# Matmul-scale-add kernel: one semaphore per transfer, mover and vector loops unrolled, rows grouped by 16, new transfer order

A Trainium2 kernel in Tile, reviewed for correctness before it was run.

## The reference

~~~python
import numpy as np
def setup_inputs():
    batch, m, k, n = 16, 512, 1024, 768
    return {
        "x": np.random.randn(batch, m, k).astype(np.float32),
        "weight": np.random.randn(k, n).astype(np.float32),
        "scale": np.float32(0.1),
        "add_value": np.random.randn(batch, m, n).astype(np.float32),
    }
def reference(x: np.ndarray, weight: np.ndarray, scale: float,
              add_value: np.ndarray) -> np.ndarray:
    return (scale * np.matmul(x, weight) + add_value).astype(np.float32)
import numpy as _np_drawn
_drawn = setup_inputs
def setup_inputs():
    _np_drawn.random.seed(67363958)
    return _drawn()
~~~

## The kernel before

This version passed the check below.

~~~python
from contextlib import ExitStack
import concourse.bass as bass
import concourse.tile as tile
from concourse import mybir
from concourse._compat import with_exitstack
P = 128
G = 8
X_SLOTS = 16
A_SLOTS = 32
CUT = 512
MM_BUFS = 4
XT_TILES = 4
VA_BUFS = 2
MOVE = 4
AHEAD = 4
STREAM = [
    ("x", 0, 4), ("w", 0, 4), ("w", 4, 4), ("x", 4, 4), ("a", 0, 8),
    ("x", 8, 4), ("x", 12, 4), ("a", 8, 8), ("x", 16, 8), ("a", 16, 8), ("x", 24, 8),
    ("a", 24, 8), ("x", 32, 8), ("m", 0, 4), ("o", 0, 8), ("o", 8, 8), ("a", 32, 8), ("x", 40, 4),
    ("x", 44, 4), ("a", 40, 8), ("x", 48, 8), ("o", 16, 8), ("o", 24, 8), ("a", 48, 4), ("a", 52, 4),
    ("x", 56, 4), ("x", 60, 4), ("a", 56, 8), ("o", 32, 8), ("o", 40, 8), ("o", 48, 8),
]
LAST = (56, 8)
MARKS = [15, 8, 7, 1]
@with_exitstack
def tile_matmul_scale_add_kernel(
    ctx: ExitStack,
    tc: tile.TileContext,
    x: bass.AP,
    weight: bass.AP,
    scale: float,
    add_value: bass.AP,
    out: bass.AP,
):
    nc = tc.nc
    bf16 = mybir.dt.bfloat16
    fp32 = mybir.dt.float32
    x_f = x.flatten_outer_dims()
    add_f = add_value.flatten_outer_dims()
    out_f = out.flatten_outer_dims()
    M, K = x_f.shape
    _, N = weight.shape
    T = M // P
    KC = K // (2 * P)
    KJ = 2 * KC
    x_v = x_f.rearrange("(g p t) k -> p g t k", p=P, t=G)
    add_v = add_f.rearrange("(g p t) n -> p g t n", p=P, t=G)
    out_v = out_f.rearrange("(g p t) n -> p g t n", p=P, t=G)
    w_v = weight.rearrange("(c p r) n -> p c (r n)", p=P, r=2)
    def rows(view, s, n):
        assert s // G == (s + n - 1) // G
        return view[:, s // G, s % G:s % G + n, :]
    const = ctx.enter_context(tc.tile_pool(name="const", bufs=1))
    psum = ctx.enter_context(
        tc.tile_pool(name="psum", bufs=1, space=bass.MemoryType.PSUM))
    xs = const.tile([P, X_SLOTS, K], fp32, name="xs")
    ao = const.tile([P, A_SLOTS, N], fp32, name="ao")
    w_bf = const.tile([P, KJ, N], bf16, name="w_bf")
    va = [const.tile([P, MOVE * KC, 4, 64], bf16, name=f"va{i}") for i in range(VA_BUFS)]
    xt = const.tile([P, XT_TILES, KC, P], fp32, name="xt")
    mm = psum.tile([P, MM_BUFS, 1024], fp32, name="mm")
    marks = const.tile([P, len(MARKS), 16 * len(MARKS)], fp32, name="marks")
    mark = tc.alloc_semaphore("mark")
    w_sem = [tc.alloc_semaphore(f"w{i}") for i in range(2)]
    x_sem = [tc.alloc_semaphore(f"x{i}") for i in range(X_SLOTS // MOVE)]
    a_sem, a_late = (tc.alloc_semaphore(n) for n in ("a", "a_late"))
    o_sem = [tc.alloc_semaphore(f"o{i}") for i in range(2)]
    by_act, by_pool, pool_go, turned, casts, done, made = (
        tc.alloc_semaphore(name)
        for name in ("by_act", "by_pool", "pool_go", "turned", "casts", "done", "made"))
    TURNED = MOVE * VA_BUFS
    MADE = TURNED + 2 + MM_BUFS - 2
    def slot(t):
        return (t + G) % A_SLOTS
    def sync_engine(eng):
        loads, stores, known = [], [], {}
        def need(sem, value):
            if known.get(sem, 0) < value:
                eng.wait_ge(sem, value)
                known[sem] = value
        for op, s, n in STREAM:
            last = s + n - 1
            if op == "m":
                for i, k in enumerate(MARKS):
                    eng.dma_start(marks[0:k, i, 0:16 * (i + 1)],
                                  w_v[0:k, 0, 0:16 * (i + 1)]).then_inc(mark, 16)
                continue
            if op == "w":
                dst = ao[:, s:s + n, :].rearrange("p (c r) n -> p c (r n)", r=2)
                move, sem = eng.dma_start(dst, w_v[:, s // 2:(s + n) // 2, :]), w_sem[s // 4]
            elif op == "x":
                k = s % X_SLOTS
                if last >= X_SLOTS:
                    moved = 8 * (last + 1 - X_SLOTS) // MOVE
                    need(by_act, moved)
                    need(by_pool, moved)
                    if n == 2 * MOVE:
                        eng.sem_inc(x_sem[k // MOVE + 1], 16)
                move = eng.dma_start(xs[:, k:k + n, :], rows(x_v, s, n))
                sem = x_sem[k // MOVE]
            elif op == "a":
                if loads:
                    need(a_sem, 16 * len(loads))
                if slot(s) == 0:
                    need(casts, KJ)
                if s >= A_SLOTS:
                    i = next(j for j, (a, b) in enumerate(stores) if a <= s - A_SLOTS < a + b)
                    need(o_sem[i % 2], 16 * (i // 2 + 1))
                move = eng.dma_start(ao[:, slot(s):slot(s) + n, :], rows(add_v, s, n))
                if s % G:
                    sem = a_late
                else:
                    sem = a_sem
                    loads.append((s, n))
            else:
                i = len(stores)
                if i > 1:
                    need(o_sem[i % 2], 16 * (i // 2))
                need(made, MADE + last + 1)
                move = eng.dma_start(rows(out_v, s, n), ao[:, slot(s):slot(s) + n, :])
                sem = o_sem[i % 2]
                stores.append((s, n))
            move.then_inc(sem, 16)
    def mover(eng, copy, parity, count, go=None):
        if go is None:
            eng.preload_act_table(mybir.ActivationFunctionType.Copy)
        with eng.Fori(16, 16 * (T // X_SLOTS) + 1, 16) as i:
            for q in range(X_SLOTS // MOVE):
                eng.wait_ge(x_sem[q], i)
                eng.wait_ge(turned, i + (4 * q - 12) if q < 3 else i)
                if go is not None:
                    eng.sem_inc(go, 1)
                k = MOVE * q
                src = xs[:, k:k + MOVE, :].rearrange("p i (c b k) -> p (i c) b k", b=4, k=64)
                for a in (parity, parity + 2):
                    for b in range(4):
                        copy(va[q % VA_BUFS][32 * b:32 * b + 32, :, a, :],
                             src[32 * a:32 * a + 32, :, b, :]).then_inc(count, 1)
    def vector_engine(eng):
        ao_g = ao.rearrange("p (g t) n -> p g t n", t=G)
        def cast_w(s, n):
            eng.wait_ge(w_sem[s // 4], 16)
            eng.tensor_copy(w_bf[:, s:s + n, :], ao[:, s:s + n, :]).then_inc(casts, n)
        def turn(move, half, moves=None):
            if half == 0:
                eng.wait_ge(by_act, moves)
                eng.wait_ge(by_pool, moves)
            q = 2 * half * KC
            eng.transpose(
                xt[:, 2 * half:2 * half + 2, :, :].rearrange("p i c m -> p (i c m)"),
                va[move % VA_BUFS][:, q:q + 2 * KC, :, :].bitcast(fp32).rearrange("p c a k -> p (c a k)"),
            ).then_inc(turned, 2)
        def finish(pair, at, products):
            eng.wait_ge(done, products)
            a = ao_g[:, at, 2 * pair:2 * pair + 2, :]
            q = 2 * (pair % 2)
            eng.scalar_tensor_tensor(
                a, mm[:, q:q + 2, 0:N], float(scale), a,
                op0=mybir.AluOpType.mult, op1=mybir.AluOpType.add).then_inc(made, 2)
        def group(i, at, last):
            eng.wait_ge(a_sem, i)
            for p in range(4):
                if p == 2 and not last:
                    eng.wait_ge(a_late, i)
                finish(p, at, i + (4 * p - 12) if p < 3 else i)
                if p < 2 or not last:
                    turn(1 if p < 2 else 0, p % 2, i + 8 if p == 2 else i)
        cast_w(0, 4)
        cast_w(4, 4)
        turn(0, 0, 8)
        turn(0, 1)
        with eng.Fori(16, 2 * T, 16) as i:
            group(i, bass.ds((i // 16) % (A_SLOTS // G), 1), False)
        s = slot(T - G) // G
        group(2 * T, slice(s, s + 1), True)
    def tensor_engine(eng):
        eng.sem_inc(turned, TURNED)
        eng.sem_inc(made, MADE)
        eng.sem_inc(a_late, 16 * (T // G - 2))
        eng.wait_ge(casts, KJ)
        with eng.Fori(TURNED + 2, TURNED + 2 + T, XT_TILES) as i:
            for q in range(XT_TILES):
                if q % 2 == 0:
                    eng.wait_ge(turned, i + q if q else i)
                    eng.wait_ge(made, i + q if q else i)
                for j in range(KJ):
                    x2 = xt[:, q, j // 2, :].bitcast(bf16).rearrange("p (m r) -> p r m", r=2)
                    for n0, n1 in ((0, CUT), (CUT, N)):
                        m = eng.matmul(
                            mm[:, q, n0:n1], x2[:, j % 2, :], w_bf[:, j, n0:n1],
                            start=(j == 0), stop=(j == KJ - 1))
                if q % 2:
                    m.then_inc(done, 4)
        eng.wait_ge(mark, 16 * len(MARKS))
    with tc.tile_critical(no_gpsimd_drain=True):
        sync_engine(nc.sync)
        mover(nc.scalar, nc.scalar.copy, 0, by_act)
        mover(nc.gpsimd, nc.gpsimd.tensor_copy, 1, by_pool, pool_go)
        vector_engine(nc.vector)
        tensor_engine(nc.tensor)
    s, n = LAST
    nc.sync.dma_start(rows(out_v, s, n), ao[:, slot(s):slot(s) + n, :])
_INS = ['x', 'weight', 'scale', 'add_value']
_OUTS = [((16, 512, 768), 'float32')]
_NUMBERS = {'scale': 0.10000000149011612}
def kernel(**inputs):
    import numpy as _np
    import concourse.bacc as _bacc
    import concourse.tile as _tile
    from concourse import mybir as _mybir
    from concourse.bass_utils import run_bass_kernel_spmd as _run
    nc = _bacc.Bacc("TRN2", target_bir_lowering=False, num_devices=1)
    arrays, args = {}, []
    for name in _INS:
        if name in _NUMBERS:
            args.append(_NUMBERS[name])
            continue
        a = _np.ascontiguousarray(inputs[name])
        if a.dtype.kind in "iu":
            a = a.astype(_np.int64)
        arrays[f"in_{name}_dram"] = a
        args.append(nc.dram_tensor(f"in_{name}_dram", a.shape, _mybir.dt.from_np(a.dtype), kind="ExternalInput").ap())
    for i, (shape, dtype) in enumerate(_OUTS):
        dt = _mybir.dt.from_np(_np.dtype(dtype))
        args.append(nc.dram_tensor(f"out_{i}_dram", shape, dt, kind="ExternalOutput").ap())
    with _tile.TileContext(nc) as tc:
        tile_matmul_scale_add_kernel(tc, *args)
    r = _run(nc, [arrays], core_ids=[0])
    got = tuple(r.results[0][f"out_{i}_dram"] for i in range(len(_OUTS)))
    return got[0]
~~~

## The change

The rewrite replaces the shared, counted DMA semaphores with one semaphore per transfer. Each consumer looks up the transfers that carry its tiles with `carriers` and waits for exactly 16 on each. The ACT, Pool and Vector programs become straight-line code with a cache of waits already made, so transfers may have any length and order that the `STREAM` text lists. Row groups of 16 allow transfers of up to 16 tiles. The weights are staged in `ao` slots 16 to 23, so the first two add loads need no wait. The marker DMAs are dropped, and the stores issued inside the critical section are awaited explicitly at the end.

~~~diff
--- before.py
+++ after.py
@@ -3,26 +3,25 @@
 import concourse.tile as tile
 from concourse import mybir
 from concourse._compat import with_exitstack
 P = 128
-G = 8
+G = 16
 X_SLOTS = 16
 A_SLOTS = 32
+W_SLOT = 16
 CUT = 512
 MM_BUFS = 4
 XT_TILES = 4
 VA_BUFS = 2
 MOVE = 4
-AHEAD = 4
-STREAM = [
-    ("x", 0, 4), ("w", 0, 4), ("w", 4, 4), ("x", 4, 4), ("a", 0, 8),
-    ("x", 8, 4), ("x", 12, 4), ("a", 8, 8), ("x", 16, 8), ("a", 16, 8), ("x", 24, 8),
-    ("a", 24, 8), ("x", 32, 8), ("m", 0, 4), ("o", 0, 8), ("o", 8, 8), ("a", 32, 8), ("x", 40, 4),
-    ("x", 44, 4), ("a", 40, 8), ("x", 48, 8), ("o", 16, 8), ("o", 24, 8), ("a", 48, 4), ("a", 52, 4),
-    ("x", 56, 4), ("x", 60, 4), ("a", 56, 8), ("o", 32, 8), ("o", 40, 8), ("o", 48, 8),
-]
-LAST = (56, 8)
-MARKS = [15, 8, 7, 1]
+STREAM = """
+    x0+4 w0+4 w4+4 x4+8 a0+8 a8+8 x12+4 x16+8 a16+16 x24+8 o0+8 x32+8 o8+8 a32+8 x40+8
+    a40+8 x48+8 o16+8 o24+8 a48+4 x56+8 a52+4 a56+8 o32+16 o48+4 o52+8 o60+4
+"""
+def transfers():
+    for word in STREAM.split():
+        s, n = word[1:].split("+")
+        yield word[0], int(s), int(n)
 @with_exitstack
 def tile_matmul_scale_add_kernel(
     ctx: ExitStack,
     tc: tile.TileContext,
@@ -40,8 +39,9 @@
     out_f = out.flatten_outer_dims()
     M, K = x_f.shape
     _, N = weight.shape
     T = M // P
+    MOVES = T // MOVE
     KC = K // (2 * P)
     KJ = 2 * KC
     x_v = x_f.rearrange("(g p t) k -> p g t k", p=P, t=G)
     add_v = add_f.rearrange("(g p t) n -> p g t n", p=P, t=G)
@@ -58,126 +58,111 @@
     w_bf = const.tile([P, KJ, N], bf16, name="w_bf")
     va = [const.tile([P, MOVE * KC, 4, 64], bf16, name=f"va{i}") for i in range(VA_BUFS)]
     xt = const.tile([P, XT_TILES, KC, P], fp32, name="xt")
     mm = psum.tile([P, MM_BUFS, 1024], fp32, name="mm")
-    marks = const.tile([P, len(MARKS), 16 * len(MARKS)], fp32, name="marks")
-    mark = tc.alloc_semaphore("mark")
-    w_sem = [tc.alloc_semaphore(f"w{i}") for i in range(2)]
-    x_sem = [tc.alloc_semaphore(f"x{i}") for i in range(X_SLOTS // MOVE)]
-    a_sem, a_late = (tc.alloc_semaphore(n) for n in ("a", "a_late"))
-    o_sem = [tc.alloc_semaphore(f"o{i}") for i in range(2)]
+    stream = list(transfers())
+    landed = [tc.alloc_semaphore(f"{op}{s}") for op, s, n in stream[:-1]]
     by_act, by_pool, pool_go, turned, casts, done, made = (
         tc.alloc_semaphore(name)
         for name in ("by_act", "by_pool", "pool_go", "turned", "casts", "done", "made"))
     TURNED = MOVE * VA_BUFS
-    MADE = TURNED + 2 + MM_BUFS - 2
-    def slot(t):
-        return (t + G) % A_SLOTS
+    MADE = TURNED + MM_BUFS
+    def carriers(op, s, n):
+        return [sem for (o, a, k), sem in zip(stream, landed)
+                if o == op and a < s + n and s < a + k]
+    def slots(op, s, n):
+        ring = X_SLOTS if op == "x" else A_SLOTS
+        k = s % ring
+        assert k + n <= ring
+        return slice(k, k + n)
+    def engine(eng):
+        known = {}
+        def need(sem, value):
+            if known.get(sem.num if hasattr(sem, "num") else id(sem), 0) < value:
+                eng.wait_ge(sem, value)
+                known[sem.num if hasattr(sem, "num") else id(sem)] = value
+        return need
+    def transfer(eng, op, s, n):
+        if op == "w":
+            dst = ao[:, W_SLOT + s:W_SLOT + s + n, :].rearrange("p (c r) n -> p c (r n)", r=2)
+            return eng.dma_start(dst, w_v[:, s // 2:(s + n) // 2, :])
+        if op == "x":
+            return eng.dma_start(xs[:, slots(op, s, n), :], rows(x_v, s, n))
+        if op == "a":
+            return eng.dma_start(ao[:, slots(op, s, n), :], rows(add_v, s, n))
+        return eng.dma_start(rows(out_v, s, n), ao[:, slots(op, s, n), :])
     def sync_engine(eng):
-        loads, stores, known = [], [], {}
-        def need(sem, value):
-            if known.get(sem, 0) < value:
-                eng.wait_ge(sem, value)
-                known[sem] = value
-        for op, s, n in STREAM:
-            last = s + n - 1
-            if op == "m":
-                for i, k in enumerate(MARKS):
-                    eng.dma_start(marks[0:k, i, 0:16 * (i + 1)],
-                                  w_v[0:k, 0, 0:16 * (i + 1)]).then_inc(mark, 16)
-                continue
-            if op == "w":
-                dst = ao[:, s:s + n, :].rearrange("p (c r) n -> p c (r n)", r=2)
-                move, sem = eng.dma_start(dst, w_v[:, s // 2:(s + n) // 2, :]), w_sem[s // 4]
-            elif op == "x":
-                k = s % X_SLOTS
-                if last >= X_SLOTS:
-                    moved = 8 * (last + 1 - X_SLOTS) // MOVE
-                    need(by_act, moved)
-                    need(by_pool, moved)
-                    if n == 2 * MOVE:
-                        eng.sem_inc(x_sem[k // MOVE + 1], 16)
-                move = eng.dma_start(xs[:, k:k + n, :], rows(x_v, s, n))
-                sem = x_sem[k // MOVE]
-            elif op == "a":
-                if loads:
-                    need(a_sem, 16 * len(loads))
-                if slot(s) == 0:
+        need = engine(eng)
+        for (op, s, n), sem in zip(stream, landed):
+            last = s + n
+            if op == "x" and last > X_SLOTS:
+                moved = 8 * -(-(last - X_SLOTS) // MOVE)
+                need(by_act, moved)
+                need(by_pool, moved)
+            if op == "a":
+                if s < W_SLOT + KJ <= A_SLOTS and last > W_SLOT:
                     need(casts, KJ)
                 if s >= A_SLOTS:
-                    i = next(j for j, (a, b) in enumerate(stores) if a <= s - A_SLOTS < a + b)
-                    need(o_sem[i % 2], 16 * (i // 2 + 1))
-                move = eng.dma_start(ao[:, slot(s):slot(s) + n, :], rows(add_v, s, n))
-                if s % G:
-                    sem = a_late
-                else:
-                    sem = a_sem
-                    loads.append((s, n))
-            else:
-                i = len(stores)
-                if i > 1:
-                    need(o_sem[i % 2], 16 * (i // 2))
-                need(made, MADE + last + 1)
-                move = eng.dma_start(rows(out_v, s, n), ao[:, slot(s):slot(s) + n, :])
-                sem = o_sem[i % 2]
-                stores.append((s, n))
-            move.then_inc(sem, 16)
+                    for old in carriers("o", s - A_SLOTS, n):
+                        need(old, 16)
+            if op == "o":
+                need(made, MADE + last)
+            transfer(eng, op, s, n).then_inc(sem, 16)
     def mover(eng, copy, parity, count, go=None):
+        need = engine(eng)
         if go is None:
             eng.preload_act_table(mybir.ActivationFunctionType.Copy)
-        with eng.Fori(16, 16 * (T // X_SLOTS) + 1, 16) as i:
-            for q in range(X_SLOTS // MOVE):
-                eng.wait_ge(x_sem[q], i)
-                eng.wait_ge(turned, i + (4 * q - 12) if q < 3 else i)
-                if go is not None:
-                    eng.sem_inc(go, 1)
-                k = MOVE * q
-                src = xs[:, k:k + MOVE, :].rearrange("p i (c b k) -> p (i c) b k", b=4, k=64)
-                for a in (parity, parity + 2):
-                    for b in range(4):
-                        copy(va[q % VA_BUFS][32 * b:32 * b + 32, :, a, :],
-                             src[32 * a:32 * a + 32, :, b, :]).then_inc(count, 1)
+        for q in range(MOVES):
+            for sem in carriers("x", MOVE * q, MOVE):
+                need(sem, 16)
+            if q >= VA_BUFS:
+                need(turned, TURNED + MOVE * (q - VA_BUFS + 1))
+            if go is not None:
+                eng.sem_inc(go, 1)
+            k = MOVE * q % X_SLOTS
+            src = xs[:, k:k + MOVE, :].rearrange("p i (c b k) -> p (i c) b k", b=4, k=64)
+            for a in (parity, parity + 2):
+                for b in range(4):
+                    copy(va[q % VA_BUFS][32 * b:32 * b + 32, :, a, :],
+                         src[32 * a:32 * a + 32, :, b, :]).then_inc(count, 1)
     def vector_engine(eng):
-        ao_g = ao.rearrange("p (g t) n -> p g t n", t=G)
+        need = engine(eng)
         def cast_w(s, n):
-            eng.wait_ge(w_sem[s // 4], 16)
-            eng.tensor_copy(w_bf[:, s:s + n, :], ao[:, s:s + n, :]).then_inc(casts, n)
-        def turn(move, half, moves=None):
-            if half == 0:
-                eng.wait_ge(by_act, moves)
-                eng.wait_ge(by_pool, moves)
+            for sem in carriers("w", s, n):
+                need(sem, 16)
+            eng.tensor_copy(w_bf[:, s:s + n, :], ao[:, W_SLOT + s:W_SLOT + s + n, :]).then_inc(casts, n)
+        def turn(pair):
+            move, half = divmod(pair, 2)
+            need(by_act, 8 * (move + 1))
+            need(by_pool, 8 * (move + 1))
+            if pair > 1:
+                need(done, 4 * (pair - 1))
             q = 2 * half * KC
             eng.transpose(
                 xt[:, 2 * half:2 * half + 2, :, :].rearrange("p i c m -> p (i c m)"),
                 va[move % VA_BUFS][:, q:q + 2 * KC, :, :].bitcast(fp32).rearrange("p c a k -> p (c a k)"),
             ).then_inc(turned, 2)
-        def finish(pair, at, products):
-            eng.wait_ge(done, products)
-            a = ao_g[:, at, 2 * pair:2 * pair + 2, :]
+        def finish(pair):
+            for sem in carriers("a", 2 * pair, 2):
+                need(sem, 16)
+            need(done, 4 * (pair + 1))
+            a = ao[:, slots("a", 2 * pair, 2), :]
             q = 2 * (pair % 2)
             eng.scalar_tensor_tensor(
                 a, mm[:, q:q + 2, 0:N], float(scale), a,
                 op0=mybir.AluOpType.mult, op1=mybir.AluOpType.add).then_inc(made, 2)
-        def group(i, at, last):
-            eng.wait_ge(a_sem, i)
-            for p in range(4):
-                if p == 2 and not last:
-                    eng.wait_ge(a_late, i)
-                finish(p, at, i + (4 * p - 12) if p < 3 else i)
-                if p < 2 or not last:
-                    turn(1 if p < 2 else 0, p % 2, i + 8 if p == 2 else i)
-        cast_w(0, 4)
-        cast_w(4, 4)
-        turn(0, 0, 8)
-        turn(0, 1)
-        with eng.Fori(16, 2 * T, 16) as i:
-            group(i, bass.ds((i // 16) % (A_SLOTS // G), 1), False)
-        s = slot(T - G) // G
-        group(2 * T, slice(s, s + 1), True)
+        for op, s, n in stream:
+            if op == "w":
+                cast_w(s, n)
+        turn(0)
+        turn(1)
+        for pair in range(T // 2):
+            finish(pair)
+            if pair + 2 < T // 2:
+                turn(pair + 2)
     def tensor_engine(eng):
         eng.sem_inc(turned, TURNED)
         eng.sem_inc(made, MADE)
-        eng.sem_inc(a_late, 16 * (T // G - 2))
         eng.wait_ge(casts, KJ)
         with eng.Fori(TURNED + 2, TURNED + 2 + T, XT_TILES) as i:
             for q in range(XT_TILES):
                 if q % 2 == 0:
@@ -190,17 +175,18 @@
                             mm[:, q, n0:n1], x2[:, j % 2, :], w_bf[:, j, n0:n1],
                             start=(j == 0), stop=(j == KJ - 1))
                 if q % 2:
                     m.then_inc(done, 4)
-        eng.wait_ge(mark, 16 * len(MARKS))
     with tc.tile_critical(no_gpsimd_drain=True):
         sync_engine(nc.sync)
         mover(nc.scalar, nc.scalar.copy, 0, by_act)
         mover(nc.gpsimd, nc.gpsimd.tensor_copy, 1, by_pool, pool_go)
         vector_engine(nc.vector)
         tensor_engine(nc.tensor)
-    s, n = LAST
-    nc.sync.dma_start(rows(out_v, s, n), ao[:, slot(s):slot(s) + n, :])
+    transfer(nc.sync, *stream[-1])
+    for (op, _, _), sem in zip(stream, landed):
+        if op == "o":
+            tc.keep_in_program_order(nc.sync.wait_ge(sem, 16))
 _INS = ['x', 'weight', 'scale', 'add_value']
 _OUTS = [((16, 512, 768), 'float32')]
 _NUMBERS = {'scale': 0.10000000149011612}
 def kernel(**inputs):
~~~

## The check

The check is the build for the chip, then a run in the instruction-level simulator with its race detector on. The run must end, and the outputs must be finite and agree with the reference within bounds. The ways it can end:

A. it passes
B. a data race: two accesses to the same memory (SBUF, PSUM or DRAM) that nothing orders
C. a semaphore race: a wait that different increments can meet, or an increment or clear that is not ordered with a wait and can change what the wait sees
D. deadlock or hang: instructions wait on each other for ever, whether the build finds the cycle, the simulator stops, or the run times out
E. NaN or inf turns up in an output or on the way
F. wrong values: finite, but they differ from the reference by more than the check allows
G. a read of memory that was never written or still holds another tile's data, or an access out of bounds
H. the build refuses the kernel: no space, an operand or instruction that the hardware rules do not allow, or a check of the builder such as low-precision accumulation
I. the chip stops the program with an error

## The review, before the run

Sizes: T = 64, KC = 4, KJ = 8, and 27 transfers of which 26 have a semaphore. The x, a and o entries each cover tiles 0 to 63 once. No entry crosses a multiple of 16, so the assert in `rows` holds, and none wraps its ring, so the assert in `slots` holds. x, add and out share one `(g p t)` layout, so G = 16 permutes them alike. SBUF use is about 196 KiB per partition, less than before by the `marks` tile.

**Landing semaphores.** Each receives a single increment of 16 and is awaited at 16. The Trainium skill's "DMA: Bandwidth & Descriptors" says that only the full count means the data has landed. No two transfers share a count. Both movers wait for every x, and Vector waits for every w and a.

**xs ring.** `moved = 8 * -(-(last - X_SLOTS) // MOVE)` gives 16 for x16, 32 for x24, 48 for x32 and 96 for x56. Each move adds 8 to `by_act` and 8 to `by_pool`. x56 refills slots 8 to 15, last read by moves 10 and 11, which 96 covers.

**ao ring.** Weights occupy slots 16 to 23. a0 and a8 fill 0 to 15 and touch no weight. a16+16 satisfies `s < W_SLOT + KJ <= A_SLOTS and last > W_SLOT`, so it waits for `casts` = 8. a32 and a40 wait for o0 and o8, a48 and a52 for o16, and a56 for o24. All those stores come earlier in the stream. Stores wait for `MADE + last`: o0+8 needs 20, which is 12 plus four finishes of 2.

**va.** Move q ≥ 2 waits for `turned` ≥ 8 + 4(q − 1). For q = 2 that is 12: the initial 8 plus turns 0 and 1, the two readers of `va[0]`.

**xt.** `need(done, 4 * (pair - 1))` means that the matmuls of pair − 2 have completed, and those are the readers of that half. PE waits 10, 12, … 72 on `turned`, whose final value is 8 + 64 = 72.

**PSUM.** `MADE` is still 12. At i = 14 PE waits for `made` ≥ 14, so finish(0) has read the banks that pair 2 overwrites. finish(pair) waits for `done` ≥ 4(pair + 1), which the last matmul of the pair raises.

**Mixed increments.** `turned` and `made` take a head start from PE and later increments from Vector. The third turn and every finish need `done`, which PE raises only after its head start. A value of 12 on `turned` therefore has one meaning, as before the change.

**Deadlock.** The SP queue is in order, so each blocking wait was traced against earlier entries:
- x24 needs move 3, so turn 3 and finish(1); together these use x0, w0, w4, x4, x12 and a0.
- x32 needs move 5, so turns through 7 and finish(5), with a8 already issued.
- x48 needs move 9, so finish(13), with a16 issued.
- x56 needs move 11, so finish(17), with a32 issued.
- o32+16 needs finish(23), with a40, x40 and x48 issued.

No wait depends on a later stream entry.

**Wait cache.** `known` lives per engine in straight-line code, so skipping a value already seen is sound. It is keyed on `sem.num`; that is wrong only if two handles share a number.

**Numerics and layout.** The casts, fp32 transposes, matmul flags and multiply-add keep their forms; only the indices that feed them change. A 16-tile transfer is 48 KiB contiguous per partition.

**Least trusted place.** The tail: `transfer(nc.sync, *stream[-1])`, then `tc.keep_in_program_order(nc.sync.wait_ge(sem, 16))` outside the critical section. The last store reads `ao` slots 28 to 31. It is ordered after the section by the tracked tile, as the old `LAST` store was. The waits name semaphores whose DMAs SP issued inside the section, so they are met wherever they fall after it. Only hoisting them ahead of the section would hang, and the wrapper is there to prevent that. The remaining doubt is whether the builder accepts such a wait there.

Chances: A 85%, B 3%, C 3%, D 3%, E 0.5%, F 1%, G 1%, H 3%, I 0.5%.

Forecast: A

## The result

The version deadlocked.

~~~text
DeadlockException: Deadlock detected!
  line 212, in kernel: with _tile.TileContext(nc) as tc:
~~~

## The repair

A later version passed the same check. Against the failing version:

~~~diff
--- before.py
+++ after.py
@@ -4,18 +4,19 @@
 from concourse import mybir
 from concourse._compat import with_exitstack
 P = 128
-G = 16
+BLOCKS = ((0, 24), (24, 24), (48, 16))
 X_SLOTS = 16
 A_SLOTS = 32
 W_SLOT = 16
 CUT = 512
 MM_BUFS = 4
 XT_TILES = 4
+LANES = 8
 VA_BUFS = 2
 MOVE = 4
 STREAM = """
-    x0+4 w0+4 w4+4 x4+8 a0+8 a8+8 x12+4 x16+8 a16+16 x24+8 o0+8 x32+8 o8+8 a32+8 x40+8
-    a40+8 x48+8 o16+8 o24+8 a48+4 x56+8 a52+4 a56+8 o32+16 o48+4 o52+8 o60+4
+    x0+4 w0+8 x4+8 a0+8 a8+8 x12+4 x16+8 a16+8 x24+8 a24+8 x32+8 o0+8 o8+8 a32+8 x40+8
+    a40+8 x48+8 x56+4 o16+8 o24+8 a48+4 x60+4 a52+4 a56+8 o32+16 o48+4 o52+8 o60+4
 """
 def transfers():
     for word in STREAM.split():
@@ -43,31 +44,36 @@
     MOVES = T // MOVE
     KC = K // (2 * P)
     KJ = 2 * KC
-    x_v = x_f.rearrange("(g p t) k -> p g t k", p=P, t=G)
-    add_v = add_f.rearrange("(g p t) n -> p g t n", p=P, t=G)
-    out_v = out_f.rearrange("(g p t) n -> p g t n", p=P, t=G)
-    w_v = weight.rearrange("(c p r) n -> p c (r n)", p=P, r=2)
+    def blocks(flat):
+        return [(s, g, flat[P * s:P * (s + g), :].rearrange("(p t) n -> p t n", t=g))
+                for s, g in BLOCKS]
+    x_v, add_v, out_v = blocks(x_f), blocks(add_f), blocks(out_f)
+    w_v = weight.rearrange("(p r) n -> p r n", p=P)
     def rows(view, s, n):
-        assert s // G == (s + n - 1) // G
-        return view[:, s // G, s % G:s % G + n, :]
+        for first, g, block in view:
+            if first <= s and s + n <= first + g:
+                return block[:, s - first:s - first + n, :]
+        raise ValueError((s, n))
     const = ctx.enter_context(tc.tile_pool(name="const", bufs=1))
     psum = ctx.enter_context(
         tc.tile_pool(name="psum", bufs=1, space=bass.MemoryType.PSUM))
     xs = const.tile([P, X_SLOTS, K], fp32, name="xs")
     ao = const.tile([P, A_SLOTS, N], fp32, name="ao")
     w_bf = const.tile([P, KJ, N], bf16, name="w_bf")
-    va = [const.tile([P, MOVE * KC, 4, 64], bf16, name=f"va{i}") for i in range(VA_BUFS)]
+    RUN = K // 4
+    va = [const.tile([P, MOVE, 4, RUN], bf16, name=f"va{i}") for i in range(VA_BUFS)]
     xt = const.tile([P, XT_TILES, KC, P], fp32, name="xt")
     mm = psum.tile([P, MM_BUFS, 1024], fp32, name="mm")
     stream = list(transfers())
-    landed = [tc.alloc_semaphore(f"{op}{s}") for op, s, n in stream[:-1]]
+    lanes = [tc.alloc_semaphore(f"lane{i}") for i in range(LANES)]
+    landed = [(lanes[i % LANES], 16 * (i // LANES + 1)) for i in range(len(stream) - 1)]
     by_act, by_pool, pool_go, turned, casts, done, made = (
         tc.alloc_semaphore(name)
         for name in ("by_act", "by_pool", "pool_go", "turned", "casts", "done", "made"))
     TURNED = MOVE * VA_BUFS
     MADE = TURNED + MM_BUFS
     def carriers(op, s, n):
-        return [sem for (o, a, k), sem in zip(stream, landed)
+        return [mark for (o, a, k), mark in zip(stream, landed)
                 if o == op and a < s + n and s < a + k]
     def slots(op, s, n):
         ring = X_SLOTS if op == "x" else A_SLOTS
@@ -77,14 +83,13 @@
     def engine(eng):
         known = {}
         def need(sem, value):
-            if known.get(sem.num if hasattr(sem, "num") else id(sem), 0) < value:
+            if known.get(id(sem), 0) < value:
                 eng.wait_ge(sem, value)
-                known[sem.num if hasattr(sem, "num") else id(sem)] = value
+                known[id(sem)] = value
         return need
     def transfer(eng, op, s, n):
         if op == "w":
-            dst = ao[:, W_SLOT + s:W_SLOT + s + n, :].rearrange("p (c r) n -> p c (r n)", r=2)
-            return eng.dma_start(dst, w_v[:, s // 2:(s + n) // 2, :])
+            return eng.dma_start(ao[:, W_SLOT + s:W_SLOT + s + n, :], w_v[:, s:s + n, :])
         if op == "x":
             return eng.dma_start(xs[:, slots(op, s, n), :], rows(x_v, s, n))
         if op == "a":
@@ -92,8 +97,10 @@
         return eng.dma_start(rows(out_v, s, n), ao[:, slots(op, s, n), :])
     def sync_engine(eng):
         need = engine(eng)
-        for (op, s, n), sem in zip(stream, landed):
+        for (op, s, n), (sem, mark) in zip(stream, landed):
             last = s + n
+            if mark > 16:
+                need(sem, mark - 16)
             if op == "x" and last > X_SLOTS:
                 moved = 8 * -(-(last - X_SLOTS) // MOVE)
                 need(by_act, moved)
@@ -103,7 +110,7 @@
                     need(casts, KJ)
                 if s >= A_SLOTS:
                     for old in carriers("o", s - A_SLOTS, n):
-                        need(old, 16)
+                        need(*old)
             if op == "o":
                 need(made, MADE + last)
             transfer(eng, op, s, n).then_inc(sem, 16)
@@ -112,14 +119,14 @@
         if go is None:
             eng.preload_act_table(mybir.ActivationFunctionType.Copy)
         for q in range(MOVES):
-            for sem in carriers("x", MOVE * q, MOVE):
-                need(sem, 16)
+            for mark in carriers("x", MOVE * q, MOVE):
+                need(*mark)
             if q >= VA_BUFS:
                 need(turned, TURNED + MOVE * (q - VA_BUFS + 1))
             if go is not None:
                 eng.sem_inc(go, 1)
             k = MOVE * q % X_SLOTS
-            src = xs[:, k:k + MOVE, :].rearrange("p i (c b k) -> p (i c) b k", b=4, k=64)
+            src = xs[:, k:k + MOVE, :].rearrange("p i (b k) -> p i b k", b=4)
             for a in (parity, parity + 2):
                 for b in range(4):
                     copy(va[q % VA_BUFS][32 * b:32 * b + 32, :, a, :],
@@ -127,23 +134,24 @@
     def vector_engine(eng):
         need = engine(eng)
         def cast_w(s, n):
-            for sem in carriers("w", s, n):
-                need(sem, 16)
-            eng.tensor_copy(w_bf[:, s:s + n, :], ao[:, W_SLOT + s:W_SLOT + s + n, :]).then_inc(casts, n)
+            for mark in carriers("w", s, n):
+                need(*mark)
+            for h in range(s, s + n, 4):
+                eng.tensor_copy(w_bf[:, h:h + 4, :], ao[:, W_SLOT + h:W_SLOT + h + 4, :]).then_inc(casts, 4)
         def turn(pair):
             move, half = divmod(pair, 2)
             need(by_act, 8 * (move + 1))
             need(by_pool, 8 * (move + 1))
             if pair > 1:
                 need(done, 4 * (pair - 1))
-            q = 2 * half * KC
+            pairs = va[move % VA_BUFS][:, 2 * half:2 * half + 2, :, :].bitcast(fp32)
             eng.transpose(
-                xt[:, 2 * half:2 * half + 2, :, :].rearrange("p i c m -> p (i c m)"),
-                va[move % VA_BUFS][:, q:q + 2 * KC, :, :].bitcast(fp32).rearrange("p c a k -> p (c a k)"),
+                xt[:, 2 * half:2 * half + 2, :, :].rearrange("p i c (a m) -> p i c a m", a=4),
+                pairs.rearrange("p i a (k c) -> p i c a k", c=KC),
             ).then_inc(turned, 2)
         def finish(pair):
-            for sem in carriers("a", 2 * pair, 2):
-                need(sem, 16)
+            for mark in carriers("a", 2 * pair, 2):
+                need(*mark)
             need(done, 4 * (pair + 1))
             a = ao[:, slots("a", 2 * pair, 2), :]
             q = 2 * (pair % 2)
@@ -159,6 +167,18 @@
             finish(pair)
             if pair + 2 < T // 2:
                 turn(pair + 2)
+    def matmul_again(eng, product, piece, weights, start, stop):
+        return eng.add_instruction(mybir.InstMatmult(
+            name=nc.get_next_instruction_name(),
+            engine=eng.engine,
+            ins=[eng.lower_ap(weights), eng.lower_ap(piece)],
+            outs=[eng.lower_ap(product)],
+            start_tensor_calc=start,
+            stop_tensor_calc=stop,
+            tile_size=(P, P),
+            tile_position=(0, 0),
+            ldweights=False,
+        ))
     def tensor_engine(eng):
         eng.sem_inc(turned, TURNED)
         eng.sem_inc(made, MADE)
@@ -170,10 +190,10 @@
                     eng.wait_ge(made, i + q if q else i)
                 for j in range(KJ):
                     x2 = xt[:, q, j // 2, :].bitcast(bf16).rearrange("p (m r) -> p r m", r=2)
-                    for n0, n1 in ((0, CUT), (CUT, N)):
-                        m = eng.matmul(
-                            mm[:, q, n0:n1], x2[:, j % 2, :], w_bf[:, j, n0:n1],
-                            start=(j == 0), stop=(j == KJ - 1))
+                    piece = x2[:, j % 2, :]
+                    flags = dict(start=(j == 0), stop=(j == KJ - 1))
+                    eng.matmul(mm[:, q, 0:CUT], piece, w_bf[:, j, 0:CUT], **flags)
+                    m = matmul_again(eng, mm[:, q, CUT:N], piece, w_bf[:, j, CUT:N], **flags)
                 if q % 2:
                     m.then_inc(done, 4)
     with tc.tile_critical(no_gpsimd_drain=True):
@@ -183,9 +203,6 @@
         vector_engine(nc.vector)
         tensor_engine(nc.tensor)
     transfer(nc.sync, *stream[-1])
-    for (op, _, _), sem in zip(stream, landed):
-        if op == "o":
-            tc.keep_in_program_order(nc.sync.wait_ge(sem, 16))
 _INS = ['x', 'weight', 'scale', 'add_value']
 _OUTS = [((16, 512, 768), 'float32')]
 _NUMBERS = {'scale': 0.10000000149011612}
~~~

## Which parts matter

Each of these was run through the same check:

- only the part of the repair at lines 70 to 87 (from `return [sem for (o, a, k), sem in zip(stream, landed)`) of the failing version: was refused by the build ("AssertionError: in_.size() = 786432, out.size() = 393216 in_.shape = (128, 4, 1536), out.shape = (128, 4, 768) /   line 212, in kernel: tile_matmul_scale_add_kernel(tc, *args) /   line 179, in tile_matmul_scale_add_kernel: sync_engine(nc.sync)")
- the repair without its part at lines 70 to 87 (from `return [sem for (o, a, k), sem in zip(stream, landed)`) of the failing version: was refused by the build ("AssertionError: in_.size() = 393216, out.size() = 786432 in_.shape = (128, 4, 768), out.shape = (128, 4, 1536) /   line 231, in kernel: tile_matmul_scale_add_kernel(tc, *args) /   line 201, in tile_matmul_scale_add_kernel: sync_engine(nc.sync)")

## Why

**Where the exception comes from.** The failing run names line 212, `with _tile.TileContext(nc) as tc:`, and not the call to the kernel below it. So the kernel body had been traced in full and the exception came while the context was being left. That is where the program is scheduled, before `_run` starts the simulator. The build found the deadlock.

**The counts inside the critical section do not close a cycle.** The waits of `sync_engine` can be followed in stream order:
- x24+8 needs 32 on `by_act` and `by_pool`, so moves 0 to 3. Move 3 needs `turned` ≥ 16, so turns 0 to 3 and `finish(1)`. Those need x0, w0, w4, x4, x12 and a0, all issued earlier.
- o0+8 needs `made` ≥ 20, so `finish(0)` to `finish(3)`, with a0.
- x32+8 needs moves up to 5, so turn 7 and `finish(5)`, with a8.
- x48+8 needs moves up to 9, so turn 15 and `finish(13)`, with a16.
- x56+8 needs moves up to 11, so turn 19 and `finish(17)`, with a32.
- o32+16 needs `finish(23)`, and o52+8 needs `finish(29)`. Their loads are all issued before them.

No wait there depends on a later stream entry.

**The likely fault is the tail.** What remains new and can block is this:

`for (op, _, _), sem in zip(stream, landed):`
`    if op == "o":`
`        tc.keep_in_program_order(nc.sync.wait_ge(sem, 16))`

`zip` stops at the 26 semaphores, so these are seven hand-written waits on SP: o0, o8, o16, o24, o32, o48 and o52. They stand outside `tc.tile_critical`. The increments they need are raised only by stores inside it. These `wait_ge` calls name no tile, so tile accesses give no edge from the section to the waits. The only other thing in the code written to order them is `keep_in_program_order`.

At least two courses of events fit the message. The scheduler may place a wait on SP ahead of the section, so SP never issues the store that would satisfy it. Or the scheduler may not count increments raised inside the section, so it sees a wait that nothing meets. The evidence does not tell these apart.

**The repair.** It deletes the three lines, and with them every hand-written wait outside the section. It keeps the unrolled movers and Vector program, `carriers`, `need`, the section, and `transfer(nc.sync, *stream[-1])` after it, so none of those, in the form it keeps, is a sufficient cause. If the tail is the cause, the deletion cures it. The version before the change also passed with no such waits.

Other parts of the repair look unrelated:
- Changing the key to `id(sem)` can at most restore a skipped wait. A skipped wait removes blocking and cannot make a cycle here.
- `BLOCKS`, the new `w_v`, the `va` and `xt` layouts and `matmul_again` change addresses and instructions, not who waits for whom.
- The eight `lanes` add waits to SP and cut the allocated semaphores from 33 to 15. The version before the change had 18. No tool message speaks of a shortage.
- The new `STREAM` order is not needed by the counts above.

**The part runs do not decide.** Both stopped on a shape mismatch in the weight transfer: 1536 against 768 columns, because `w_v` and the `w` branch of `transfer` must change together. Neither reached scheduling.

**Smallest candidate repair:** delete the three tail lines only. Not run. That the tail alone caused the deadlock therefore rests on elimination, not on an isolating run.

## On a chip

The build stopped, so nothing shown ran on a chip. If the waits stand on SP ahead of the stores that raise their semaphores, a chip would hang too, since by the Trainium skill's "Trainium Architecture — The Big Picture" each engine runs its own instruction stream and synchronizes only through semaphores; if they stand after the section, the code's increments would meet them and only the builder objects. Nothing shown says which.

## The review in hindsight

The stream trace stands, and the review named the tail as the place that deserved least trust. It then closed the suspicion with "Only hoisting them ahead of the section would hang, and the wrapper is there to prevent that." That took the name `keep_in_program_order` as proof of an order. Nothing in the code shows what the call orders, or whether the scheduler sees increments raised inside `tc.tile_critical`.

The sentence before it, "so they are met wherever they fall after it", is right about the counts, but it covers waits that do fall after the section; it settles neither that placement nor what the builder makes of them. The review ordered the last store by the tracked tile but did not note that the waits lack that edge: that store reads `ao` and so gets an edge from the section, while a bare `wait_ge` names no tile and gets no such edge. That difference could be read before any run.

The remaining doubt was put down as a refusal (H, 3%), with D also at 3%. A wait outside the section on increments raised inside it belonged under D, with a much larger share.

## What to carry to other kernels

When a change adds a hand-written semaphore wait outside a critical section, ask what orders it after the increments inside the section. A bare wait names no tile, so an order that a neighbouring DMA gets from its operands does not by itself carry over to it. Do not accept a helper's name as that order; treat it as an open deadlock risk until something shows what it does. Also ask whether the wait is needed, and, if it is dropped, what else holds the end of the kernel until those stores have landed: here the versions before and after passed the same check without one, but that check is a simulator run and does not show this for a chip.
